# A change to a kernel

A Trainium2 kernel in Tile. Each change is traced through the code before it is run; then its result is given, and at the end why.

## The inputs

From the reference program:

~~~python
D_MODEL = 1024
BATCH = 1
SEQ = 512
DEPTH = 1
GRID_W = 64
CTX_LEN = 256
N_HEADS = 4
D_KEY = D_MODEL // 2
D_VAL = D_MODEL
HEAD_K = D_KEY // N_HEADS
HEAD_V = D_VAL // N_HEADS
DECAY_RANK = 16
DECAY_TAU = 16.0
CHUNK = 64
D_CONV = D_MODEL
CONV_W = 3
D_FF = ((-(-8 * D_MODEL // 3)) + 255) // 256 * 256
EPS = 1e-6
IN_SPLITS = (D_KEY, D_KEY, D_VAL, D_VAL, 2 * DECAY_RANK, D_CONV, D_CONV, D_CONV, D_MODEL, D_MODEL)
N_IN = sum(IN_SPLITS)
kernel_name = "hybrid_gla_shortconv_dit_block"
_drawn_inputs = setup_inputs
def setup_inputs(seed: int = 0) -> dict:
    key = jax.random.key(seed)
    ks = jax.random.split(key, 20)
    nrm = lambda k, shape, s: jax.random.normal(k, shape, jnp.float32) * s
    return {
        "x": nrm(ks[0], (BATCH, SEQ, D_MODEL), 1.0),
        "c": nrm(ks[1], (BATCH, D_MODEL), 1.0),
        "ctx": nrm(ks[2], (BATCH, CTX_LEN, D_MODEL), 1.0),
        "c_ctx": nrm(ks[3], (D_MODEL,), 1.0),
        "w_ada": nrm(ks[4], (DEPTH, D_MODEL, 6 * D_MODEL), 0.5 * D_MODEL ** -0.5),
        "b_ada": nrm(ks[5], (DEPTH, 6 * D_MODEL), 0.01),
        "g_mix": 1.0 + nrm(ks[6], (DEPTH, D_MODEL), 0.02),
        "w_in": nrm(ks[7], (DEPTH, D_MODEL, N_IN), D_MODEL ** -0.5),
        "w_dec_up": nrm(ks[8], (DEPTH, 2, DECAY_RANK, D_KEY), DECAY_RANK ** -0.5),
        "b_dec": nrm(ks[9], (DEPTH, 2, D_KEY), 0.1),
        "g_head": 1.0 + nrm(ks[10], (DEPTH, HEAD_V), 0.02),
        "w_gla_out": nrm(ks[11], (DEPTH, D_VAL, D_MODEL), D_VAL ** -0.5),
        "w_conv": nrm(ks[12], (DEPTH, CONV_W, D_CONV), CONV_W ** -0.5),
        "w_conv_out": nrm(ks[13], (DEPTH, D_CONV, D_MODEL), D_CONV ** -0.5),
        "w_mix_out": nrm(ks[14], (DEPTH, D_MODEL, D_MODEL), D_MODEL ** -0.5),
        "g_ffn": 1.0 + nrm(ks[15], (DEPTH, D_MODEL), 0.02),
        "w_ffn_in": nrm(ks[16], (DEPTH, D_MODEL, 2 * D_FF), D_MODEL ** -0.5),
        "w_ffn_out": nrm(ks[17], (DEPTH, D_FF, D_MODEL), D_FF ** -0.5),
        "g_final": 1.0 + nrm(ks[18], (D_MODEL,), 0.02),
    }
def setup_inputs(seed=0):
    import zlib
    import numpy as np
    out = dict(_drawn_inputs(seed))
    spreads = {}
    factors = {'ctx': 14.554,
     'c_ctx': 22.611,
     'b_ada': 4.45,
     'g_mix': 6.622,
     'w_dec_up': 3.214,
     'b_dec': 64.0,
     'g_head': 176.717,
     'g_ffn': 64.0,
     'g_final': 23.818}
    for name, (base, spread) in spreads.items():
        noise = np.random.default_rng([zlib.crc32(name.encode()), seed]).standard_normal(out[name].shape)
        drawn = base * np.exp(spread * noise) if base else spread * noise
        out[name] = __import__('jax').numpy.asarray(drawn.astype(out[name].dtype))
    for name, factor in factors.items():
        out[name] = (out[name] * factor).astype(out[name].dtype)
    return out
~~~

## The kernel

This version passes the check below.

~~~python
from contextlib import ExitStack
import concourse.bass as bass
import concourse.tile as tile
from concourse import mybir
from concourse._compat import with_exitstack
from concourse.masks import make_identity
F32 = mybir.dt.float32
F32R = mybir.dt.float32r
BF16 = mybir.dt.bfloat16
U8 = mybir.dt.uint8
AF = mybir.ActivationFunctionType
ALU = mybir.AluOpType
PSUM = bass.MemoryType.PSUM
P = 128
D = 1024
KT = D // P
T = 512
TC = 256
NT = T // P
NC_ = TC // P
H = 4
HV = 256
CH = 64
DFF = 2816
FT = DFF // P
EPS = 1e-6
INV_TAU = 1.0 / 16.0
QSCALE = 128.0 ** -0.5
CQ, CK, CV, CG, CD = 0, 512, 1024, 2048, 3072
CCB, CCC, CCH, CGA, CGB = 3104, 4128, 5152, 6176, 7200
R_C, R_CC, R_GM, R_GF, R_BA, R_GH, R_BD, R_WC, R_N = 0, 8, 16, 24, 32, 80, 82, 90, 114
@with_exitstack
def hybrid_block(ctx: ExitStack, tc: tile.TileContext, x, c, ctxt, c_ctx, w_ada, b_ada, g_mix, w_in,
                 w_dec_up, b_dec, g_head, w_gla_out, w_conv, w_conv_out, w_mix_out, g_ffn,
                 w_ffn_in, w_ffn_out, g_final, out):
    nc = tc.nc
    x, ctxt, out = x[0], ctxt[0], out[0]
    w_ada, w_in, w_gla_out, w_conv_out, w_mix_out = (w[0] for w in (w_ada, w_in, w_gla_out, w_conv_out, w_mix_out))
    w_ffn_in, w_ffn_out = w_ffn_in[0], w_ffn_out[0]
    cst = ctx.enter_context(tc.tile_pool(name="cst", bufs=1))
    wp = ctx.enter_context(tc.tile_pool(name="wp", bufs=3))
    up = ctx.enter_context(tc.tile_pool(name="up", bufs=1))
    sm = ctx.enter_context(tc.tile_pool(name="sm", bufs=4))
    ps = ctx.enter_context(tc.tile_pool(name="ps", bufs=8, space=PSUM))
    NU = 34
    NX = 49
    def u2(name, dt=F32, shape=(P, 512)):
        return up.tile(list(shape), dt, tag="u2", name=name, bufs=NU)
    def ux(name, dt=F32, shape=(P, 512)):
        return ep.tile(list(shape), dt, tag="ux", name=name, bufs=NX)
    def bank(name, shape=(P, 512)):
        return ps.tile(list(shape), F32, tag="ps", name=name, bufs=3)
    def gbank(name, shape=(P, 512)):
        return ps.tile(list(shape), F32, tag="pg", name=name, bufs=5)
    def f32(ap):
        return ap.bitcast(F32)
    def split(src, hi, lo):
        nc.scalar.copy(hi, src)
        nc.vector.tensor_sub(lo, src, f32(hi))
    def raw_unit(src, name):
        a, b = src.shape[0] // P, src.shape[1]
        r = wp.tile([P, a, b], F32, tag="raw", name=f"r_{name}", bufs=4)
        nc.sync.dma_start(r, src.rearrange("(a p) b -> p a b", p=P))
        return r
    def split_raw(r, name):
        shp = list(r.shape)
        hi = wp.tile(shp, F32R, tag="whi", name=f"h_{name}", bufs=3)
        lo = wp.tile(shp, F32R, tag="wlo", name=f"l_{name}", bufs=3)
        split(r, hi, lo)
        return hi, lo
    class Slab:
        def __init__(self, w, c0, n, name, k0=0, k1=KT):
            per = 1024 // n
            self.u = []
            for k in range(k0, k1, per):
                e = min(k + per, k1)
                hl = split_raw(raw_unit(w[k * P:e * P, c0:c0 + n], f"{name}_{k}"), f"{name}_{k}")
                self.u += [(hl, i) for i in range(e - k)]
            self.k0 = k0
        def at(self, k, cs):
            (hi, lo), i = self.u[k - self.k0]
            return hi[:, i, cs], lo[:, i, cs]
    def mm3(o, a, b, start, stop):
        nc.tensor.matmul(o, a[0], b[0], start=start, stop=False)
        nc.tensor.matmul(o, a[0], b[1], start=False, stop=False)
        nc.tensor.matmul(o, a[1], b[0], start=False, stop=stop)
    ident = cst.tile([P, P], F32, name="ident")
    make_identity(nc, ident)
    ones = cst.tile([P, P], F32, name="ones")
    nc.vector.memset(ones, 1.0)
    eps = cst.tile([P, 1], F32, name="eps")
    nc.vector.memset(eps, EPS)
    smask = cst.tile([P, TC + T], BF16, name="smask")
    nc.vector.memset(smask, 1.0)
    nc.vector.memset(smask.rearrange("p (n c) -> p n c", c=CH)[:, :, 0:1], 0.0)
    zeros = cst.tile([P, T], BF16, name="zeros")
    nc.vector.memset(zeros, 0.0)
    masks = []
    for d in range(2):
        m = u2(f"m{d}")
        s = 1 if d == 0 else -1
        nc.gpsimd.memset(m, 1.0)
        nc.gpsimd.affine_select(out=m[:, :P], in_=m[:, :P], compare_op=ALU.is_ge, fill=0.0, base=0,
                                pattern=[[s, P]], channel_multiplier=-s)
        mk = cst.tile([P, NT, P], U8, name=f"mask{d}")
        for s_ in range(NT):
            nc.vector.tensor_copy(mk[:, s_, :], m[:, :P])
        masks.append(mk)
    vrow = u2("vrow")
    for r0, src in ((R_C, c), (R_CC, c_ctx.unsqueeze(0)), (R_GM, g_mix), (R_GF, g_ffn), (R_BA, b_ada), (R_GH, g_head)):
        n = src.shape[1] // P
        nc.sync.dma_start(vrow[r0:r0 + n, :P], src.rearrange("o (r f) -> (o r) f", f=P))
    nc.sync.dma_start(vrow[R_BD:R_BD + 8, :P], b_dec[0].rearrange("d (r f) -> (d r) f", f=P))
    nc.sync.dma_start(vrow[R_WC:R_WC + 24, :P], w_conv[0].rearrange("d (r f) -> (d r) f", f=P))
    vps = bank("vps")
    nc.tensor.transpose(vps[:, :R_N], vrow[:R_N, :P], ident[:R_N, :R_N])
    vec = cst.tile([P, R_N], F32, name="vec")
    nc.vector.tensor_copy(vec, vps[:, :R_N])
    c2 = cst.tile([P, 16], F32, name="c2")
    nc.scalar.activation(c2, vec[:, R_C:R_C + 16], AF.Silu)
    c2v = c2.rearrange("p (s k) -> p k s", s=2)
    def rstd_of(ss, n, width, name):
        r = sm.tile([P, n], F32, tag=f"rs{n}", name=f"rs_{name}")
        nc.scalar.activation(r, ss, AF.Ln, bias=eps, scale=1.0 / width)
        nc.scalar.activation(r, r, AF.Exp, scale=-0.5)
        return r
    hp = tc.alloc_tile_pool(name="hp", bufs=1)
    xsT = hp.tile([P, KT, T], F32, name="xsT")
    xcT = hp.tile([P, KT, TC], F32, name="xcT")
    for i in range(NT + NC_):
        src, dst, j = (x, xsT, i) if i < NT else (ctxt, xcT, i - NT)
        xt = raw_unit(src[j * P:(j + 1) * P, :], f"x{i}")[:, 0, :]
        junk = wp.tile([P, D], F32, tag="whi", name=f"junk{i}", bufs=3)
        ss = sm.tile([P, 1], F32, tag="ss", name=f"ss{i}")
        nc.scalar.activation(junk, xt, AF.Square, accum_out=ss)
        r = rstd_of(ss, 1, D, f"x{i}")
        xs = wp.tile([P, D], F32, tag="wlo", name=f"xs{i}", bufs=3)
        nc.vector.tensor_scalar_mul(xs, xt, r)
        for hh_ in range(2):
            tp = gbank(f"xtp{i}_{hh_}", (P, 4, P))
            for k in range(4):
                nc.tensor.transpose(tp[:, k, :], xs[:, (hh_ * 4 + k) * P:(hh_ * 4 + k + 1) * P], ident)
            nc.any.tensor_copy(dst[:, hh_ * 4:hh_ * 4 + 4, j * P:(j + 1) * P], tp)
    modT = cst.tile([P, 16, 2], F32, name="modT")
    for s_ in range(8):
        row = gbank(f"ada{s_}")
        for q in range(2):
            r = raw_unit(w_ada[q * 512:(q + 1) * 512, s_ * 256:(s_ + 1) * 256], f"wa{s_}_{q}")
            for k in range(4):
                nc.tensor.matmul(row[0:2, :256], c2v[:, q * 4 + k, :], r[:, k, :],
                                 start=(q + k == 0), stop=(q == 1 and k == 3))
        rsb = sm.tile([2, 256], F32, tag="adar", name=f"adar{s_}", bufs=2)
        nc.vector.tensor_copy(rsb, row[0:2, :256])
        cp = gbank(f"adac{s_}")
        for k in range(2):
            nc.tensor.transpose(cp[:, 2 * k:2 * k + 2], rsb[:, k * P:(k + 1) * P], ident[0:2, 0:2])
        nc.vector.tensor_tensor(modT[:, 2 * s_:2 * s_ + 2, :], cp[:, 0:4].rearrange("p (f s) -> p f s", s=2),
                                vec[:, R_BA + 2 * s_:R_BA + 2 * s_ + 2].unsqueeze(2).broadcast_to([P, 2, 2]), ALU.add)
    gs = cst.tile([P, KT, 2], F32, name="gs")
    nc.vector.scalar_tensor_tensor(gs, modT[:, KT:2 * KT, :], 1.0,
                                   vec[:, R_GM:R_GM + KT].unsqueeze(2).broadcast_to([P, KT, 2]), ALU.add, ALU.mult)
    h, hc = [], []
    for k in range(KT):
        tmp = u2(f"ht{k}")
        nc.vector.tensor_scalar(tmp, xsT[:, k, :], gs[:, k, 0:1], modT[:, k, 0:1], ALU.mult, ALU.add)
        hi, lo = u2(f"hh{k}", F32R), u2(f"hl{k}", F32R)
        split(tmp, hi, lo)
        h.append((hi, lo))
        if k % 2 == 0:
            tmp = u2(f"hct{k}", F32, (P, 2, TC))
            hi, lo = u2(f"hch{k}", F32R, (P, 2, TC)), u2(f"hcl{k}", F32R, (P, 2, TC))
            for m in range(2):
                nc.vector.tensor_scalar(tmp[:, m, :], xcT[:, k + m, :], gs[:, k + m, 1:2], modT[:, k + m, 1:2],
                                        ALU.mult, ALU.add)
            split(tmp, hi, lo)
            hc += [(hi[:, m, :], lo[:, m, :]) for m in range(2)]
    hp.release()
    def proj(slab, j, name, rhs=None, lo=0, n=T, o=None):
        rhs = rhs or h
        o = bank(name) if o is None else o
        for k in range(KT):
            mm3(o[:, lo:lo + n], slab.at(k, slice(j * P, (j + 1) * P)),
                (rhs[k][0][:, lo:lo + n], rhs[k][1][:, lo:lo + n]), k == 0, k == KT - 1)
        return o
    wdu = cst.tile([P, 512], F32R, name="wdu")
    wraw = u2("wraw")
    whi_ = u2("wdhi", F32R)
    for d in range(2):
        for r in range(4):
            nc.sync.dma_start(wraw[d * 64 + r * 16:d * 64 + r * 16 + 16, :], w_dec_up[0, d])
    nc.vector.tensor_copy(whi_, wraw)
    for d in range(2):
        a = d * 64
        nc.vector.tensor_copy(wdu[a:a + 32, :], f32(whi_)[a:a + 32, :])
        nc.vector.tensor_sub(wdu[a + 32:a + 64, :], wraw[a + 32:a + 64, :], f32(whi_)[a + 32:a + 64, :])
    ddT = cst.tile([P, TC + T], F32R, name="ddT")
    gp = tc.alloc_tile_pool(name="gp", bufs=1)
    og = []
    def g3(name, bufs, dt=F32, tag="g3"):
        return gp.tile([P, TC + T], dt, tag=tag, name=name, bufs=bufs)
    TP = []
    for d in range(2):
        t = gp.tile([P, NT, P], F32, name=f"TP{d}")
        nc.vector.memset(t, 0.0)
        TP.append(t)
    for hd in range(H):
        n = HV + 32 if hd == 0 else HV
        units = []
        per = 1024 // n
        for k in range(0, KT, per):
            e = min(k + per, KT)
            r = wp.tile([P, e - k, n], F32, tag="raw", name=f"r_v{hd}_{k}", bufs=4)
            nc.sync.dma_start(r[:, :, :HV], w_in[k * P:e * P, CV + hd * HV:CV + (hd + 1) * HV].rearrange("(a p) b -> p a b", p=P))
            if hd == 0:
                nc.sync.dma_start(r[:, :, HV:], w_in[k * P:e * P, CD:CD + 32].rearrange("(a p) b -> p a b", p=P))
            hi, lo = split_raw(r, f"v{hd}_{k}")
            units += [(hi[:, i, :], lo[:, i, :]) for i in range(e - k)]
        v = []
        for i in range(NC_ + NT):
            o = bank(f"v{hd}_{i}")
            for k in range(KT):
                a = hc[k] if i < NC_ else h[k]
                j = (i if i < NC_ else i - NC_) * P
                a = (a[0][:, j:j + P], a[1][:, j:j + P])
                mm3(o[:, :n], a, units[k], k == 0, k == KT - 1)
            hi = gp.tile([P, HV], F32R, tag="vhi", name=f"vh{hd}_{i}", bufs=12)
            lo = gp.tile([P, HV], F32R, tag="vlo", name=f"vl{hd}_{i}", bufs=12)
            split(o[:, :HV], hi, lo)
            v.append((hi, lo))
            if hd == 0:
                st = gp.tile([P, 2, 2, 2, 16], F32, tag="st", name=f"st{i}", bufs=2)
                ddr = o[:, HV:HV + 32].rearrange("p (d r) -> p d r", d=2)
                ddh = gp.tile([P, 2, 16], F32R, tag="ddh", name=f"ddh{i}", bufs=2)
                nc.vector.tensor_copy(ddh, ddr)
                for m in range(2):
                    nc.vector.tensor_copy(st[:, :, m, 0, :], f32(ddh))
                    nc.vector.tensor_sub(st[:, :, m, 1, :], ddr, f32(ddh))
                tp = bank(f"ddt{i}")
                nc.tensor.transpose(tp[:, :P], st.rearrange("p a b c d -> p (a b c d)"), ident)
                nc.vector.tensor_copy(ddT[:, i * P:(i + 1) * P], tp[:, :P])
        r = []
        for q in range(2):
            t = wp.tile([P, 4, 256], F32, tag="raw", name=f"r_kq{hd}_{q}", bufs=4)
            nc.sync.dma_start(t[:, :, 0:P], w_in[q * 512:(q + 1) * 512, CK + hd * P:CK + (hd + 1) * P].rearrange("(a p) b -> p a b", p=P))
            nc.sync.dma_start(t[:, :, P:], w_in[q * 512:(q + 1) * 512, CQ + hd * P:CQ + (hd + 1) * P].rearrange("(a p) b -> p a b", p=P))
            r.append(split_raw(t, f"kq{hd}_{q}"))
        kq = Slab.__new__(Slab)
        kq.u, kq.k0 = [(r[k // 4], k % 4) for k in range(KT)], 0
        kT = g3(f"kT{hd}", 2, tag="kT")
        o = proj(kq, 0, f"kc{hd}", rhs=hc, n=TC)
        nc.scalar.copy(kT[:, :TC], o[:, :TC])
        o = proj(kq, 0, f"kl{hd}")
        nc.scalar.copy(kT[:, TC:], o)
        o = proj(kq, 1, f"q{hd}")
        qT = gp.tile([P, T], F32, tag="qT", name=f"qT{hd}", bufs=2)
        nc.vector.tensor_scalar_mul(qT, o, QSCALE)
        gsl = Slab(w_in, CG + hd * HV, HV, f"g{hd}")
        sg = []
        for j in range(2):
            o = proj(gsl, j, f"g{hd}_{j}")
            t = gp.tile([P, T], F32, tag="sg", name=f"sg{hd}_{j}", bufs=4)
            nc.scalar.activation(t, o, AF.Silu)
            sg.append(t)
        oacc = []
        for i in range(2):
            oacc.append(gbank(f"o{hd}{i}", (P, 2, HV)))
            nc.tensor.matmul(oacc[i].rearrange("p s c -> p (s c)"), zeros[:, :P], zeros, start=True, stop=False)
        for d in range(2):
            bd = vec[:, R_BD + d * H + hd:R_BD + d * H + hd + 1]
            t1, la, b = g3(f"t1_{hd}{d}", 4), g3(f"la_{hd}{d}", 4), g3(f"b_{hd}{d}", 4)
            for (o0, n_) in ((0, TC), (TC, T)):
                z = gbank(f"z{hd}{d}{o0}")
                nc.tensor.matmul(z[:, :n_], wdu[d * 64:(d + 1) * 64, hd * P:(hd + 1) * P], ddT[d * 64:(d + 1) * 64, o0:o0 + n_],
                                 start=True, stop=True)
                nc.scalar.activation(t1[:, o0:o0 + n_], z[:, :n_], AF.Abs, bias=bd)
                nc.vector.tensor_scalar(la[:, o0:o0 + n_], z[:, :n_], bd, 0.0, ALU.add, ALU.min)
            nc.scalar.activation(t1, t1, AF.Exp, scale=-1.0)
            nc.scalar.activation(t1, t1, AF.Ln, bias=1.0)
            nc.vector.tensor_sub(la, la, t1)
            if d == 0:
                nc.vector.tensor_tensor_scan(b, smask, la, 0.0, ALU.mult, ALU.add)
                mid, last = CH // 2 - 1, CH - 1
                first_half, second_half = 0, 1
            else:
                nc.vector.tensor_tensor_scan(b[:, ::-1], smask, la[:, ::-1], 0.0, ALU.mult, ALU.add)
                mid, last = CH // 2, 0
                first_half, second_half = 1, 0
            bc = b.rearrange("p (n c) -> p n c", c=CH)
            NCH = (TC + T) // CH
            NLC = T // CH
            lat = bc[:, TC // CH:, :]
            X1 = gp.tile([P, NLC, CH], F32, tag="g2", name=f"X1_{hd}{d}", bufs=6)
            nc.vector.tensor_tensor(X1, lat, lat[:, :, mid:mid + 1].broadcast_to([P, NLC, CH]), ALU.subtract)
            k2 = g3(f"k2_{hd}{d}", 4)
            k2c = k2.rearrange("p (n c) -> p n c", c=CH)
            nc.vector.tensor_tensor(k2c, bc, bc[:, :, last:last + 1].broadcast_to([P, NCH, CH]), ALU.subtract)
            q1 = gp.tile([P, T], F32, tag="g2", name=f"q1_{hd}{d}", bufs=6)
            k1 = gp.tile([P, T], F32, tag="g2", name=f"k1_{hd}{d}", bufs=6)
            q2 = gp.tile([P, T], F32, tag="g2", name=f"q2_{hd}{d}", bufs=6)
            X1f = X1.rearrange("p n c -> p (n c)")
            nc.scalar.activation(q1, X1f, AF.Exp, scale=INV_TAU)
            nc.scalar.activation(k1, X1f, AF.Exp, scale=-INV_TAU)
            nc.scalar.activation(q2, b[:, TC:], AF.Exp, scale=INV_TAU)
            nc.scalar.activation(k2, k2, AF.Exp, scale=-INV_TAU)
            ed = sm.tile([P, NCH], F32, tag="ed", name=f"ed{hd}{d}")
            nc.scalar.activation(ed, bc[:, :, last], AF.Exp, scale=INV_TAU)
            nc.vector.tensor_mul(q1, q1, qT)
            nc.vector.tensor_mul(k1, k1, kT[:, TC:])
            nc.vector.tensor_mul(q2, q2, qT)
            nc.vector.tensor_mul(k2, k2, kT)
            F = gbank(f"F{hd}{d}", (P, NT, P))
            nc.tensor.matmul(F.rearrange("p s c -> p (s c)"), zeros[:, :P], zeros, start=True, stop=True)
            HC = CH // 2
            for s_ in range(NT):
                for c_ in range(2):
                    for hf in range(2):
                        ko = c_ * CH + hf * HC
                        q0, q1_ = (c_ * CH, (c_ + 1) * CH) if hf == first_half else (ko, ko + HC)
                        nc.tensor.matmul(F[ko:ko + HC, s_, q0:q1_], k1[:, s_ * P + ko:s_ * P + ko + HC],
                                         q1[:, s_ * P + q0:s_ * P + q1_], start=True, stop=True)
                ko, qo = first_half * CH, second_half * CH
                nc.tensor.matmul(F[ko:ko + CH, s_, qo:qo + CH], k2[:, TC + s_ * P + ko:TC + s_ * P + ko + CH],
                                 q2[:, s_ * P + qo:s_ * P + qo + CH], start=True, stop=True)
            nc.vector.copy_predicated(TP[d], masks[d], F)
            ed2 = ed.rearrange("p (s a) -> p s a", a=2)
            NS = NCH // 2
            q2p = q2.rearrange("p (s a c) -> p s a c", a=2, c=CH)
            k2p = k2.rearrange("p (s a c) -> p s a c", a=2, c=CH)
            nc.vector.tensor_tensor(q2p[:, :, second_half, :], q2p[:, :, second_half, :],
                                    ed2[:, NC_:, first_half:first_half + 1].broadcast_to([P, NT, CH]), ALU.mult)
            nc.vector.tensor_tensor(k2p[:, :, first_half, :], k2p[:, :, first_half, :],
                                    ed2[:, :, second_half:second_half + 1].broadcast_to([P, NS, CH]), ALU.mult)
            dec = sm.tile([P, NS], F32, tag="dec", name=f"dec{hd}{d}")
            nc.vector.tensor_tensor(dec, ed2[:, :, 0], ed2[:, :, 1], ALU.mult)
            qh = gp.tile([P, T], F32R, tag="qh", name=f"qh{hd}{d}", bufs=2)
            ql = gp.tile([P, T], F32R, tag="ql", name=f"ql{hd}{d}", bufs=2)
            split(q2, qh, ql)
            order = list(range(NS)) if d == 0 else [1, 0] + list(range(NS - 1, NC_ - 1, -1))
            S = None
            for idx, s_ in enumerate(order):
                if s_ >= NC_:
                    sh = gp.tile([P, HV], F32R, tag="Sh", name=f"Sh{hd}{d}{s_}", bufs=3)
                    sl_ = gp.tile([P, HV], F32R, tag="Sl", name=f"Sl{hd}{d}{s_}", bufs=3)
                    split(S, sh, sl_)
                    i = s_ - NC_
                    mm3(oacc[i // 2][:, i % 2, :], (qh[:, i * P:(i + 1) * P], ql[:, i * P:(i + 1) * P]), (sh, sl_), False, False)
                if idx == NS - 1:
                    break
                tp = gbank(f"kt{hd}{d}{s_}")
                nc.tensor.transpose(tp[:, :P], k2[:, s_ * P:(s_ + 1) * P], ident)
                kh = gp.tile([P, P], F32R, tag="kh", name=f"kh{hd}{d}{s_}", bufs=3)
                kl = gp.tile([P, P], F32R, tag="kl", name=f"kl{hd}{d}{s_}", bufs=3)
                split(tp[:, :P], kh, kl)
                kv = gbank(f"kv{hd}{d}{s_}")
                mm3(kv[:, :HV], (kh, kl), v[s_], True, True)
                Sn = gp.tile([P, HV], F32, tag="S", name=f"S{hd}{d}{s_}", bufs=4)
                if S is None:
                    nc.vector.tensor_copy(Sn, kv[:, :HV])
                else:
                    nc.vector.scalar_tensor_tensor(Sn, S, dec[:, s_:s_ + 1], kv[:, :HV], ALU.mult, ALU.add)
                S = Sn
        pf = gp.tile([P, T], F32, tag="g2", name=f"pf{hd}", bufs=6)
        ph = gp.tile([P, T], F32R, tag="ph", name=f"ph{hd}")
        pl = gp.tile([P, T], F32R, tag="pl", name=f"pl{hd}")
        nc.vector.tensor_add(pf, TP[0].rearrange("p s c -> p (s c)"), TP[1].rearrange("p s c -> p (s c)"))
        split(pf, ph, pl)
        ss = sm.tile([P, NT], F32, tag="sso", name=f"sso{hd}")
        ops = []
        for s_ in range(NT):
            o = oacc[s_ // 2][:, s_ % 2, :]
            sl = slice(s_ * P, (s_ + 1) * P)
            mm3(o, (ph[:, sl], pl[:, sl]), v[NC_ + s_], False, s_ % 2 == 1)
            ops.append(o)
        for s_ in range(NT):
            junk = gp.tile([P, HV], F32, tag="junk", name=f"ju{hd}{s_}")
            nc.scalar.activation(junk, ops[s_], AF.Square, accum_out=ss[:, s_:s_ + 1])
        r = rstd_of(ss, NT, HV, f"o{hd}")
        ot = [gbank(f"ot{hd}{j}") for j in range(2)]
        for s_ in range(NT):
            on = gp.tile([P, HV], F32, tag="on", name=f"on{hd}{s_}", bufs=2)
            nc.vector.tensor_scalar_mul(on, ops[s_], r[:, s_:s_ + 1])
            for j in range(2):
                nc.tensor.transpose(ot[j][:, s_ * P:(s_ + 1) * P], on[:, j * P:(j + 1) * P], ident)
        for j in range(2):
            t = u2(f"og{hd}{j}")
            nc.vector.scalar_tensor_tensor(t, ot[j], vec[:, R_GH + j:R_GH + j + 1], sg[j], ALU.mult, ALU.mult)
            og.append(t)
    mg = []
    for pr in range(KT // 2):
        sl_ = Slab(w_in, CGB + pr * 256, 256, f"gb{pr}")
        for j in range(2):
            o = proj(sl_, j, f"gb{pr}{j}")
            t = u2(f"m{pr}{j}")
            nc.scalar.activation(t, o, AF.Sigmoid)
            mg.append(t)
    gp.release()
    ep = ctx.enter_context(tc.tile_pool(name="ep", bufs=1))
    gt1 = [ux(f"gt1{i}") for i in range(2)]
    gt2 = [ux(f"gt2{i}") for i in range(2)]
    mod2 = cst.tile([P, 16], F32, name="mod2")
    for i in range(2):
        nc.sync.dma_start(gt1[i], b_ada[0, 2 * D + i * 512:2 * D + (i + 1) * 512].partition_broadcast(P))
        nc.sync.dma_start(gt2[i], b_ada[0, 5 * D + i * 512:5 * D + (i + 1) * 512].partition_broadcast(P))
    def ada_acc(s_):
        acc = ux(f"acc{s_}", F32, (P, 256))
        for q in range(2):
            r = raw_unit(w_ada[q * 512:(q + 1) * 512, s_ * 256:(s_ + 1) * 256], f"wa{s_}_{q}")
            for k in range(4):
                ck = c2[:, q * 4 + k:q * 4 + k + 1]
                if q + k == 0:
                    nc.vector.tensor_scalar_mul(acc, r[:, k, :], ck)
                else:
                    nc.vector.scalar_tensor_tensor(acc, r[:, k, :], ck, acc, ALU.mult, ALU.add)
        return acc
    def ada_gate(gt, m, q):
        acc = ada_acc(m * 4 + q)
        o = gbank(f"gt{m}{q}")
        nc.tensor.matmul(o[:, :256], ones, acc, start=True, stop=True)
        g_ = gt[q // 2][:, (q % 2) * 256:(q % 2 + 1) * 256]
        nc.vector.tensor_add(g_, g_, o[:, :256])
    def ada_mod(q):
        acc = ada_acc(12 + q)
        o = gbank(f"md{q}")
        for j in range(2):
            nc.tensor.matmul(o[:, 2 * j:2 * j + 2], acc[:, j * P:(j + 1) * P], ones[:, 0:2], start=True, stop=True)
        nc.vector.tensor_tensor(mod2[:, 2 * q:2 * q + 2], o[:, 0:4].rearrange("p (f s) -> p f s", s=2)[:, :, 0],
                                vec[:, R_BA + 24 + 2 * q:R_BA + 24 + 2 * q + 2], ALU.add)
    ada_steps = [lambda q=q: ada_gate(gt1, 2, q) for q in range(4)] + [lambda q=q: ada_mod(q) for q in range(8)]
    ada_steps += [lambda q=q: ada_gate(gt2, 5, q) for q in range(4)]
    ROWS, GW = T // CH, 64
    cu = []
    for pr in range(KT // 2):
        ada_steps.pop(0)()
        sl_ = Slab(w_in, CCC + pr * 256, 256, f"cc{pr}")
        ccs = []
        for j in range(2):
            o = proj(sl_, j, f"cc{pr}{j}")
            t = ux(f"cc{pr}{j}")
            nc.scalar.copy(t, o)
            ccs.append(t)
        ada_steps.pop(0)()
        sl_ = Slab(w_in, CCH + pr * 256, 256, f"ch{pr}")
        ucs = []
        for j in range(2):
            ct = 2 * pr + j
            o = proj(sl_, j, f"ch{pr}{j}")
            t = ux(f"u{ct}", F32, (P, ROWS, GW))
            nc.vector.tensor_mul(t, o.rearrange("p (r w) -> p r w", w=GW), ccs[j].rearrange("p (r w) -> p r w", w=GW))
            uc = ux(f"uc{ct}", F32, (P, ROWS, GW))
            w_ = [vec[:, R_WC + i * KT + ct:R_WC + i * KT + ct + 1] for i in range(3)]
            nc.vector.tensor_scalar_mul(uc, t, w_[1])
            nc.vector.scalar_tensor_tensor(uc[:, :, 1:], t[:, :, :GW - 1], w_[0], uc[:, :, 1:], ALU.mult, ALU.add)
            nc.vector.scalar_tensor_tensor(uc[:, :, :GW - 1], t[:, :, 1:], w_[2], uc[:, :, :GW - 1], ALU.mult, ALU.add)
            ucs.append(uc)
        ada_steps.pop(0)()
        sl_ = Slab(w_in, CCB + pr * 256, 256, f"cb{pr}")
        for j in range(2):
            o = proj(sl_, j, f"cb{pr}{j}")
            t = ux(f"cbu{pr}{j}")
            nc.vector.tensor_mul(t, o, ucs[j].rearrange("p r w -> p (r w)"))
            hi, lo = ux(f"cuh{pr}{j}", F32R), ux(f"cul{pr}{j}", F32R)
            split(t, hi, lo)
            cu.append((hi, lo))
    for pr in range(KT // 2):
        sl_ = Slab(w_conv_out, pr * 256, 256, f"co{pr}")
        for j in range(2):
            o = proj(sl_, j, f"yc{pr}{j}", rhs=cu)
            nc.vector.tensor_mul(mg[2 * pr + j], o, mg[2 * pr + j])
    oghl = []
    for i, t in enumerate(og):
        hi, lo = ux(f"ogh{i}", F32R), ux(f"ogl{i}", F32R)
        split(t, hi, lo)
        oghl.append((hi, lo))
    me = []
    for pr in range(KT // 2):
        sl_ = Slab(w_in, CGA + pr * 256, 256, f"ga{pr}")
        sa = []
        for j in range(2):
            o = proj(sl_, j, f"ga{pr}{j}")
            t = ux(f"sa{pr}{j}")
            nc.scalar.activation(t, o, AF.Sigmoid)
            sa.append(t)
        sl_ = Slab(w_gla_out, pr * 256, 256, f"go{pr}")
        for j in range(2):
            i = 2 * pr + j
            o = proj(sl_, j, f"yg{pr}{j}", rhs=oghl)
            t = ux(f"yg{pr}{j}")
            nc.vector.tensor_mul(t, o, sa[j])
            nc.vector.tensor_add(t, t, mg[i])
            hi, lo = ux(f"meh{i}", F32R), ux(f"mel{i}", F32R)
            split(t, hi, lo)
            me.append((hi, lo))
    for st_ in ada_steps:
        st_()
    gs2 = cst.tile([P, KT], F32, name="gs2")
    nc.vector.scalar_tensor_tensor(gs2, mod2[:, KT:], 1.0, vec[:, R_GF:R_GF + KT], ALU.add, ALU.mult)
    x1 = []
    for t in range(NT):
        xt = [u2(f"x1_{t}{i}") for i in range(2)]
        for i in range(2):
            nc.sync.dma_start(xt[i], x[t * P:(t + 1) * P, i * 512:(i + 1) * 512])
        x1.append(xt)
    sso = cst.tile([P, NT, 2], F32, name="ssm")
    h2 = [(u2(f"h2h{k}", F32R), u2(f"h2l{k}", F32R)) for k in range(KT)]
    for ch in range(2):
        sl_ = Slab(w_mix_out, ch * 512, 512, f"mx{ch}")
        for t in range(NT):
            o = gbank(f"mx{ch}{t}")
            for k in range(KT):
                mm3(o, tuple(a[:, t * P:(t + 1) * P] for a in me[k]), sl_.at(k, slice(0, 512)), k == 0, k == KT - 1)
            tmp = u2(f"mt{ch}{t}")
            nc.vector.tensor_mul(tmp, o, gt1[ch])
            nc.vector.tensor_add(x1[t][ch], x1[t][ch], tmp)
            nc.scalar.activation(tmp, x1[t][ch], AF.Square, accum_out=sso[:, t, ch:ch + 1])
    for t in range(NT):
        ss = sm.tile([P, 1], F32, tag="ss", name=f"s2_{t}")
        nc.vector.tensor_add(ss, sso[:, t, 0:1], sso[:, t, 1:2])
        r = rstd_of(ss, 1, D, f"f{t}")
        for q in range(2):
            xs = u2(f"xs2_{t}{q}")
            nc.vector.tensor_scalar_mul(xs, x1[t][q], r)
            tp = gbank(f"x1t{t}{q}", (P, 4, P))
            for k in range(4):
                kk = 4 * q + k
                nc.tensor.transpose(tp[:, k, :], xs[:, k * P:(k + 1) * P], ident)
            tmp = u2(f"h2t{t}{q}", F32, (P, 4, P))
            for k in range(4):
                kk = 4 * q + k
                nc.vector.tensor_scalar(tmp[:, k, :], tp[:, k, :], gs2[:, kk:kk + 1], mod2[:, kk:kk + 1], ALU.mult, ALU.add)
                split(tmp[:, k, :], h2[kk][0][:, t * P:(t + 1) * P], h2[kk][1][:, t * P:(t + 1) * P])
    act = []
    for pr in range(FT // 2):
        sa_ = Slab(w_ffn_in, pr * 256, 256, f"fa{pr}")
        sil = []
        for j in range(2):
            o = bank(f"fa{pr}{j}")
            if pr == 0:
                proj(sa_, j, "", rhs=h2, lo=0, n=256, o=o)
                proj(sa_, j, "", rhs=h2, lo=256, n=256, o=o)
            else:
                proj(sa_, j, "", rhs=h2, o=o)
            t = u2(f"sil{pr}{j}")
            nc.scalar.activation(t, o, AF.Silu)
            sil.append(t)
        sb_ = Slab(w_ffn_in, DFF + pr * 256, 256, f"fb{pr}")
        for j in range(2):
            o = proj(sb_, j, f"fb{pr}{j}", rhs=h2)
            nc.vector.tensor_mul(sil[j], sil[j], o)
            hi, lo = ux(f"ah{pr}{j}", F32R), ux(f"al{pr}{j}", F32R)
            split(sil[j], hi, lo)
            act.append((hi, lo))
    gfb = [u2(f"gfb{i}") for i in range(2)]
    for i in range(2):
        nc.sync.dma_start(gfb[i], g_final[i * 512:(i + 1) * 512].partition_broadcast(P))
    sso = cst.tile([P, NT, 2], F32, name="ssf")
    for ch in range(2):
        sl_ = Slab(w_ffn_out, ch * 512, 512, f"fo{ch}", 0, FT)
        obs = [(gbank if (t + ch) % 2 else bank)(f"fo{ch}{t}") for t in range(NT)]
        for k in range(FT):
            for t in range(NT):
                mm3(obs[t], tuple(a[:, t * P:(t + 1) * P] for a in act[k]), sl_.at(k, slice(0, 512)), k == 0, k == FT - 1)
        for t in range(NT):
            tmp = u2(f"ft{ch}{t}")
            nc.vector.tensor_mul(tmp, obs[t], gt2[ch])
            nc.vector.tensor_add(x1[t][ch], x1[t][ch], tmp)
            nc.scalar.activation(tmp, x1[t][ch], AF.Square, accum_out=sso[:, t, ch:ch + 1])
    for t in range(NT):
        ss = sm.tile([P, 1], F32, tag="ss", name=f"sf{t}")
        nc.vector.tensor_add(ss, sso[:, t, 0:1], sso[:, t, 1:2])
        r = rstd_of(ss, 1, D, f"fin{t}")
        for i in range(2):
            nc.vector.scalar_tensor_tensor(x1[t][i], x1[t][i], r, gfb[i], ALU.mult, ALU.mult)
            nc.sync.dma_start(out[t * P:(t + 1) * P, i * 512:(i + 1) * 512], x1[t][i])
_INS = ["x", "c", "ctx", "c_ctx", "w_ada", "b_ada", "g_mix", "w_in", "w_dec_up", "b_dec", "g_head", "w_gla_out",
        "w_conv", "w_conv_out", "w_mix_out", "g_ffn", "w_ffn_in", "w_ffn_out", "g_final"]
_OUTS = [((1, 512, 1024), "float32")]
def kernel(**inputs):
    import numpy as _np
    import concourse.bacc as _bacc
    import concourse.tile as _tile
    from concourse import mybir as _mybir
    from concourse.bass_utils import run_bass_kernel_spmd as _run
    nc = _bacc.Bacc("TRN2", target_bir_lowering=False, num_devices=1, dynamic_dma_scratch_size=1024)
    arrays, args = {}, []
    for name in _INS:
        a = _np.ascontiguousarray(inputs[name])
        arrays[f"in_{name}_dram"] = a
        args.append(nc.dram_tensor(f"in_{name}_dram", a.shape, _mybir.dt.from_np(a.dtype), kind="ExternalInput").ap())
    for i, (shape, dtype) in enumerate(_OUTS):
        dt = _mybir.dt.from_np(_np.dtype(dtype))
        args.append(nc.dram_tensor(f"out_{i}_dram", shape, dt, kind="ExternalOutput").ap())
    with _tile.TileContext(nc) as tc:
        hybrid_block(tc, *args)
    r = _run(nc, [arrays], core_ids=[0])
    return r.results[0]["out_0_dram"]
~~~

## The check

Each version is built for the chip and then run in the instruction-level simulator with its race detector on. The run must end, and the outputs must be finite and agree with the reference within bounds. A version can fail by a data race, a semaphore race, a deadlock, NaN or inf, wrong values, a read of memory that it has not written, or a refusal by the build. The simulator fills memory that was never written with NaN and refuses most reads of bytes that still belong to an earlier tile. Tile gives a tile its slot at its first write; tiles of one tag take their slots in the order in which the code first writes them, while other ready work may be reordered; a deadlock over slots is found when the kernel is built.

## Change 1, to the kernel above

~~~diff
--- before.py
+++ after.py
@@ -43,7 +43,7 @@
     sm = ctx.enter_context(tc.tile_pool(name="sm", bufs=4))
     ps = ctx.enter_context(tc.tile_pool(name="ps", bufs=8, space=PSUM))
     NU = 34
-    NX = 49
+    NX = 45
     def u2(name, dt=F32, shape=(P, 512)):
         return up.tile(list(shape), dt, tag="u2", name=name, bufs=NU)
     def ux(name, dt=F32, shape=(P, 512)):
@@ -64,8 +64,8 @@
         return r
     def split_raw(r, name):
         shp = list(r.shape)
-        hi = wp.tile(shp, F32R, tag="whi", name=f"h_{name}", bufs=3)
-        lo = wp.tile(shp, F32R, tag="wlo", name=f"l_{name}", bufs=3)
+        hi = wp.tile(shp, F32R, tag="whi", name=f"h_{name}", bufs=4)
+        lo = wp.tile(shp, F32R, tag="wlo", name=f"l_{name}", bufs=4)
         split(r, hi, lo)
         return hi, lo
     class Slab:
@@ -130,11 +130,11 @@
     for i in range(NT + NC_):
         src, dst, j = (x, xsT, i) if i < NT else (ctxt, xcT, i - NT)
         xt = raw_unit(src[j * P:(j + 1) * P, :], f"x{i}")[:, 0, :]
-        junk = wp.tile([P, D], F32, tag="whi", name=f"junk{i}", bufs=3)
+        junk = wp.tile([P, D], F32, tag="whi", name=f"junk{i}", bufs=4)
         ss = sm.tile([P, 1], F32, tag="ss", name=f"ss{i}")
         nc.scalar.activation(junk, xt, AF.Square, accum_out=ss)
         r = rstd_of(ss, 1, D, f"x{i}")
-        xs = wp.tile([P, D], F32, tag="wlo", name=f"xs{i}", bufs=3)
+        xs = wp.tile([P, D], F32, tag="wlo", name=f"xs{i}", bufs=4)
         nc.vector.tensor_scalar_mul(xs, xt, r)
         for hh_ in range(2):
             tp = gbank(f"xtp{i}_{hh_}", (P, 4, P))
@@ -195,6 +195,7 @@
         nc.vector.tensor_sub(wdu[a + 32:a + 64, :], wraw[a + 32:a + 64, :], f32(whi_)[a + 32:a + 64, :])
     ddT = cst.tile([P, TC + T], F32R, name="ddT")
     gp = tc.alloc_tile_pool(name="gp", bufs=1)
+    tc.keep_in_program_order(nc.scalar.preload_act_table_set("natural_log_exp_and_others"))
     og = []
     def g3(name, bufs, dt=F32, tag="g3"):
         return gp.tile([P, TC + T], dt, tag=tag, name=name, bufs=bufs)
@@ -254,13 +255,6 @@
         o = proj(kq, 1, f"q{hd}")
         qT = gp.tile([P, T], F32, tag="qT", name=f"qT{hd}", bufs=2)
         nc.vector.tensor_scalar_mul(qT, o, QSCALE)
-        gsl = Slab(w_in, CG + hd * HV, HV, f"g{hd}")
-        sg = []
-        for j in range(2):
-            o = proj(gsl, j, f"g{hd}_{j}")
-            t = gp.tile([P, T], F32, tag="sg", name=f"sg{hd}_{j}", bufs=4)
-            nc.scalar.activation(t, o, AF.Silu)
-            sg.append(t)
         oacc = []
         for i in range(2):
             oacc.append(gbank(f"o{hd}{i}", (P, 2, HV)))
@@ -383,8 +377,15 @@
                 nc.tensor.transpose(ot[j][:, s_ * P:(s_ + 1) * P], on[:, j * P:(j + 1) * P], ident)
         for j in range(2):
             t = u2(f"og{hd}{j}")
-            nc.vector.scalar_tensor_tensor(t, ot[j], vec[:, R_GH + j:R_GH + j + 1], sg[j], ALU.mult, ALU.mult)
+            nc.vector.tensor_scalar_mul(t, ot[j], vec[:, R_GH + j:R_GH + j + 1])
             og.append(t)
+    for hd in range(H):
+        sl_ = Slab(w_in, CG + hd * HV, HV, f"g{hd}")
+        for j in range(2):
+            o = proj(sl_, j, f"g{hd}_{j}")
+            t = u2(f"sg{hd}_{j}")
+            nc.scalar.activation(t, o, AF.Silu)
+            nc.vector.tensor_mul(og[2 * hd + j], og[2 * hd + j], t)
     mg = []
     for pr in range(KT // 2):
         sl_ = Slab(w_in, CGB + pr * 256, 256, f"gb{pr}")
@@ -396,11 +397,9 @@
     gp.release()
     ep = ctx.enter_context(tc.tile_pool(name="ep", bufs=1))
     gt1 = [ux(f"gt1{i}") for i in range(2)]
-    gt2 = [ux(f"gt2{i}") for i in range(2)]
     mod2 = cst.tile([P, 16], F32, name="mod2")
     for i in range(2):
         nc.sync.dma_start(gt1[i], b_ada[0, 2 * D + i * 512:2 * D + (i + 1) * 512].partition_broadcast(P))
-        nc.sync.dma_start(gt2[i], b_ada[0, 5 * D + i * 512:5 * D + (i + 1) * 512].partition_broadcast(P))
     def ada_acc(s_):
         acc = ux(f"acc{s_}", F32, (P, 256))
         for q in range(2):
@@ -426,7 +425,6 @@
         nc.vector.tensor_tensor(mod2[:, 2 * q:2 * q + 2], o[:, 0:4].rearrange("p (f s) -> p f s", s=2)[:, :, 0],
                                 vec[:, R_BA + 24 + 2 * q:R_BA + 24 + 2 * q + 2], ALU.add)
     ada_steps = [lambda q=q: ada_gate(gt1, 2, q) for q in range(4)] + [lambda q=q: ada_mod(q) for q in range(8)]
-    ada_steps += [lambda q=q: ada_gate(gt2, 5, q) for q in range(4)]
     ROWS, GW = T // CH, 64
     cu = []
     for pr in range(KT // 2):
@@ -490,6 +488,10 @@
             hi, lo = ux(f"meh{i}", F32R), ux(f"mel{i}", F32R)
             split(t, hi, lo)
             me.append((hi, lo))
+    gt2 = [u2(f"gt2{i}") for i in range(2)]
+    for i in range(2):
+        nc.sync.dma_start(gt2[i], b_ada[0, 5 * D + i * 512:5 * D + (i + 1) * 512].partition_broadcast(P))
+    ada_steps += [lambda q=q: ada_gate(gt2, 5, q) for q in range(4)]
     for st_ in ada_steps:
         st_()
     gs2 = cst.tile([P, KT], F32, name="gs2")
~~~

### Trace

1. The diff in order.
 - `NX` 49 to 45: tag "ux", 2048-byte slots in `ep`.
 - `split_raw`, `junk`, `xs`: tags "whi" and "wlo" in `wp`, bufs 3 to 4.
 - After `gp` is allocated: `tc.keep_in_program_order(nc.scalar.preload_act_table_set("natural_log_exp_and_others"))`, one new ScalarE instruction.
 - The per-head gate slab `gsl` and tag "sg" (4 slots in `gp`) are removed.
 - `og` is written as `ot[j]` times the head gain only.
 - A new loop over `hd` computes the gates into "u2" tiles `sg{hd}_{j}` and multiplies `og` in place.
 - `gt2` goes from tag "ux" to "u2"; its two DMAs and the `ada_steps +=` line for its four ada steps move behind the `me` loop.

2. Space. "whi" and "wlo" are sized by [P, 4, 256] F32 = 4096 bytes, so `wp` grows by 2 × 4096 = 8192. While `gp` is live, "sg" at 4 × 512 × 4 = 8192 bytes is gone: net 0. While `ep` is live, 4 × 2048 = 8192 bytes are gone: net 0. While `hp` is live the total does grow by 8192. `hp` holds 8×512×4 + 8×256×4 = 24576 bytes. Against that, `gp` holds at least "g3" 12288, "vhi" 12288 and "vlo" 12288, already 36864. The `hp` phase is therefore below the `gp` phase by more than the growth, and the peaks are unchanged.

3. Do all users of "whi" and "wlo" agree on bufs? `split_raw`, `junk` and `xs` are the only ones and all say 4. A count to settle: the slab of `w_mix_out` has `per` = 1024 // 512 = 2, hence four units, while `for t ... for k` keeps unit 0 alive until t = 3. With 3 slots the old code needed the matmuls of t = 1..3 on unit 0 to run ahead, which four "pg" banks of the five allow. With 4 slots all four units fit. More slots only loosen this.

4. "ux" with 45 slots. In the convolution phase the live tiles are `gt1` 2, `cu` up to 16, and per pair `acc`, `cc` 2, `u`, `uc` 2, `cbu`: about 25. Then `oghl` 16 follows the last reader of `cu` in program order; even if both are held, 2 + 16 + 16 = 34. In the `me` loop: 2 + 16 (`oghl`) + 16 (`me`) + 2 (`sa`) + 1 (`yg`) = 37. In the FFN, `act` has FT = 22 entries of two tiles = 44, all alive until `w_ffn_out` is consumed. If `gt2` were still in "ux" the count would be 46 and the last `al` could never get a slot. It is not: `gt2 = [u2(f"gt2{i}") for i in range(2)]`. `gt1` and `me` have their last readers in the mix loop, before `act`. So 44 ≤ 45, with one spare.

5. "u2" with 34 slots. After the norm, `h` holds 16 and `hc` holds 8 (four even k, hi and lo). `wraw` and `whi_` come and go. `og` adds 2 per head: at the end of head 3, 16 + 8 + 8 = 32 even if `hc` were still held. The first gate tile takes slot 33, the second slot 34; each is freed by its `tensor_mul` into `og`, which needs no further "u2" slot. `hc` is last read in head 3, so slots come back there too. Then `mg`: 16 + 8 + 8 = 32, plus two gate tiles at most, which drain.

6. Can an early `gt2` DMA starve something? First writes follow code order, so `gt2` comes after all of `mg`: 32 + 2 = 34. Until `x1` the code between takes no "u2" tile: it uses `ux`, `bank`, `gbank`. `h` is last read by `proj(sl_, j, f"ga{pr}{j}")`, `og` by `split(t, hi, lo)` into `oghl`, `mg` by `tensor_add(t, t, mg[i])`. All run without `x1`, so `x1` then finds slots. Later: `gt2` 2 + `x1` 8 + `h2` 16 = 26, leaving 8 for `mt`, `xs2`, `h2t`, `sil` 2 per pair. At the tail `h2` is done; `gfb` and `ft` fit. No cycle over slots.

7. The ada step list. Before the loop it holds 4 `gt1` gates and 8 mods = 12. The loop pops three per pair over 4 pairs = 12: first trip gates 0, 1, 2; second gate 3, mods 0, 1; last trip mods 5, 6, 7. The list is exactly empty, never popped below zero. `ada_steps += ...` then adds the four gates with m = 5, rows 20 to 23, as before. The lambdas name `gt2`, which is bound just above. `mod2` is complete before `gs2` reads it.

8. Who writes `gt2` before it is read? The two DMAs write [P, 512] each, whole tiles, traced before `nc.vector.tensor_add(g_, g_, o[:, :256])`. The first reader beyond that is `nc.vector.tensor_mul(tmp, obs[t], gt2[ch])` in the last phase. Tile adds the waits. All bytes are covered.

9. The gate arithmetic. Was: (ot × gain) × silu. Now: `nc.vector.tensor_scalar_mul(t, ot[j], vec[:, R_GH + j:...])`, then `nc.vector.tensor_mul(og[2 * hd + j], og[2 * hd + j], t)`. `og` is appended j = 0, 1 per head, so index 2·hd + j matches: head 0 gives 0, 1; head 3 gives 6, 7. The slab columns CG + hd·256 and `slice(j * P, ...)` are the old ones. The only other reader of `og` is the `oghl` split, traced later. Operands: one PSUM input with a [P, 1] SBUF scalar, then two SBUF inputs at partition 0. The Trainium skill allows VectorE one PSUM tensor input, and a pointer scalar does not count.

10. PSUM. The new loop uses `bank` through `proj`, tag "ps", each bank freed by its Silu. "pg" still sees 2 `oacc` plus 3 rotating and then 2 `ot`. 3 + 5 = 8 banks. The removed block left no pending consumer: `sg[j]` is named nowhere else.

11. The preload. The Trainium skill lists `natural_log_exp_and_others` as holding exp and ln, with copy and abs in every set, and says the back end puts a load before each activation that needs one; a function not in the set, such as Silu, then costs a load rather than a wrong value. Could pinning the instruction form a cycle? ScalarE work traced before it (norm, `split` of `h` and `hc`) depends on nothing traced after it; its "u2" need, 24 plus temporaries, fits 34. So the cut at that point is satisfiable. Whether the two builder methods accept this call is not visible in the printed lines; the name of the set is right and no data operand is involved.

12. Race check on the `gp` to `ep` handover: the new loop stands before `gp.release()` but touches only `up`, `wp`, `ps`. `ep` reuses space under the release dependency as before.

13. Weighing. No fault was found. The riskiest new count is the 44 `act` tiles in 45 "ux" slots, closed by `gt2` moving to `u2`; next is the `ada_steps` list, closed by 12 pops of 12. The remaining uncertainty is the preload call itself. The forecast is that the check is passed.

Verdict before the run: it passes the check (chance of passing: 87 in 100).

### Result

The version passed the check.

## Why change 1 passed

A near version deadlocked:

~~~text
DeadlockException: Deadlock detected!
Tile al101_7713 (needed by I-7715, InstTensorTensor from kernel.py::59) is waiting for a slot of tag 'ux' of pool 'ep' (bufs=45); all of that tag's slots are held by ah00_6302, ah01_6332, ah100_7682, ah101_7712, ah10_6440, ah11_6470, ah20_6578, ah21_6608, ah30_6716, ah31_6746, ah40_6854, ah41_6884, ah50_6992, ah51_7022, ah60_7130, ah61_7160, ah70_7268, ah71_7298, ah80_7406, ah81_7436, ah90_7544, ah91_7574, al00_6303, al01_6333, al100_7683, al10_6441, al11_6471, al20_6579, al21_6609, al30_6717, al31_6747, al40_6855, al41_6885, al50_6993, al51_7023, al60_7131, al61_7161, al70_7269, al71_7299, al [cut]
[cut]
~~~

From that version to this one:

~~~diff
--- before.py
+++ after.py
@@ -398,9 +398,7 @@
     ep = ctx.enter_context(tc.tile_pool(name="ep", bufs=1))
     gt1 = [ux(f"gt1{i}") for i in range(2)]
-    gt2 = [ux(f"gt2{i}") for i in range(2)]
     mod2 = cst.tile([P, 16], F32, name="mod2")
     for i in range(2):
         nc.sync.dma_start(gt1[i], b_ada[0, 2 * D + i * 512:2 * D + (i + 1) * 512].partition_broadcast(P))
-        nc.sync.dma_start(gt2[i], b_ada[0, 5 * D + i * 512:5 * D + (i + 1) * 512].partition_broadcast(P))
     def ada_acc(s_):
         acc = ux(f"acc{s_}", F32, (P, 256))
@@ -428,5 +426,4 @@
                                 vec[:, R_BA + 24 + 2 * q:R_BA + 24 + 2 * q + 2], ALU.add)
     ada_steps = [lambda q=q: ada_gate(gt1, 2, q) for q in range(4)] + [lambda q=q: ada_mod(q) for q in range(8)]
-    ada_steps += [lambda q=q: ada_gate(gt2, 5, q) for q in range(4)]
     ROWS, GW = T // CH, 64
     cu = []
@@ -492,4 +489,8 @@
             split(t, hi, lo)
             me.append((hi, lo))
+    gt2 = [u2(f"gt2{i}") for i in range(2)]
+    for i in range(2):
+        nc.sync.dma_start(gt2[i], b_ada[0, 5 * D + i * 512:5 * D + (i + 1) * 512].partition_broadcast(P))
+    ada_steps += [lambda q=q: ada_gate(gt2, 5, q) for q in range(4)]
     for st_ in ada_steps:
         st_()
~~~

The place that decides is tag `ux` in the FFN. `act` collects FT = 22 pairs of `ah` and `al` tiles, 44 in all, and all stay alive until the `w_ffn_out` loop reads them. Change 1 cuts `NX` to 45. `gt1` and `me` have their last readers in the `w_mix_out` loop, so only `gt2` could still overlap `act`: its last reader is `nc.vector.tensor_mul(tmp, obs[t], gt2[ch])`, after `obs` is finished by `k == FT - 1`, which reads the last pair of `act`.

The near version wrote `gt2 = [ux(f"gt2{i}") for i in range(2)]`, so it needed 44 + 2 = 46 slots of 45. Its message names `al101` as the waiting tile of tag 'ux' with bufs=45. Before it is cut, the list of holders prints 22 `ah` and 17 `al` tiles; by the code 21 `al` tiles come before `al101`, which makes 43. By the code the other two are the `gt2` tiles, the only other `ux` tiles with a reader after `act`, and the repair, which moves only `gt2`, passes. The wait is circular, since `gt2` is freed only after `al101` is consumed.

`gt2 = [u2(f"gt2{i}") for i in range(2)]` breaks it: 44 of 45 in `ux`, and 2 + 8 (`x1`) + 16 (`h2`) = 26 of 34 in `u2`. The kernel before change 1 was protected by `NX = 49`.

The deciding rule is from the message and the code: a tag's tiles alive at once must not exceed its `bufs`.

The trace in hindsight. The forecast was right. Step 4 decided it: it counted 44 `act` tiles against 45 slots and stated that with `gt2` still in "ux" "the count would be 46", which is the near version's deadlock. Steps 5 and 6 rightly checked that `u2` could take `gt2`: 34 of 34 at the first write, 26 of 34 later. Step 11 left the behaviour of `keep_in_program_order` and `preload_act_table_set` open, as unprinted; the pass settles that the build accepts them here. Their effect on a chip is not run.

To carry over. When a change lowers the `bufs` of a tag, count the tiles of that tag alive together at the widest phase, including any tile allocated much earlier whose last reader comes after that phase. Where such a tile moves to another tag, count that tag at the tile's first write as well.
